# A change to a kernel

A Trainium2 kernel in raw Bass. Each change is traced through the code before it is run; then its result is given, and at the end why.

## The inputs

From the reference program:

~~~python
D_MODEL = 1024
BATCH = 1
SEQ = 2048
DEPTH = 2
DEC_BATCH = 8
DEC_SEQ = 1
PAST_LEN = 2048
PAGE_SIZE = 128
D_MIX = D_MODEL
A_HEADS = 8
A_KV_HEADS = 2
A_HEAD_DIM = 64
A_GROUP = A_HEADS // A_KV_HEADS
A_WIDTH = A_HEADS * A_HEAD_DIM
KV_WIDTH = A_KV_HEADS * A_HEAD_DIM
WINDOW = 128
BLOCK = 128
ROPE_THETA = 10000.0
B_WIDTH = D_MIX // 4
B_HEAD_DIM = 64
B_HEADS = B_WIDTH // B_HEAD_DIM
DECAY_LORA = 32
AAA_LORA = 32
B_SHIFT = 3 * B_WIDTH + DECAY_LORA + AAA_LORA
LNX_EPS = 1e-5 * 8 ** 2
C_WIDTH = D_MIX - A_WIDTH - B_WIDTH
C_BLOCKS = 4
C_BLOCK_DIM = C_WIDTH // C_BLOCKS
CONV_W = 4
LRU_C = 8.0
EPS = 1e-6
IN_SIZES = (A_WIDTH, KV_WIDTH, KV_WIDTH, A_WIDTH, B_SHIFT, B_WIDTH, C_WIDTH, C_WIDTH)
P_IN = sum(IN_SIZES)
IN_OFFSETS = tuple(int(o) for o in np.cumsum(IN_SIZES)[:-1])
B_OFFSETS = (B_WIDTH, 2 * B_WIDTH, 3 * B_WIDTH, 3 * B_WIDTH + DECAY_LORA)
kernel_name = "hymba_swa_rwkv7_rglru_step"
~~~

The reference program's inputs, by name, type and shape:

~~~text
x_prompt: float32 [1, 2048, 1024]
x_sample: float32 [8, 1, 1024]
c_prompt: float32 [1, 1024]
c_sample: float32 [8, 1024]
cache_swa_k: float32 [2, 8, 128, 2, 64]
cache_swa_v: float32 [2, 8, 128, 2, 64]
state_rwkv_shift: float32 [2, 8, 832]
state_rwkv_wkv: float32 [2, 8, 4, 64, 64]
state_lru_conv: float32 [2, 8, 3, 256]
state_lru_h: float32 [2, 8, 256]
norm_pre: float32 [2, 1024]
norm_post: float32 [2, 1024]
w_mod: float32 [2, 1024, 3072]
b_mod: float32 [2, 3072]
w_in: float32 [2, 1024, 2880]
w_out: float32 [2, 1024, 1024]
attn_sinks: float32 [2, 8]
rwkv_mu: float32 [2, 832]
rwkv_w0: float32 [2, 256]
rwkv_w_up: float32 [2, 32, 256]
rwkv_a0: float32 [2, 256]
rwkv_a_up: float32 [2, 32, 256]
rwkv_k_k: float32 [2, 256]
rwkv_k_a: float32 [2, 256]
rwkv_r_k: float32 [2, 4, 64]
rwkv_lnx_w: float32 [2, 256]
rwkv_lnx_b: float32 [2, 256]
lru_conv_w: float32 [2, 4, 256]
lru_conv_b: float32 [2, 256]
lru_gate_a_w: float32 [2, 4, 64, 64]
lru_gate_a_b: float32 [2, 256]
lru_gate_x_w: float32 [2, 4, 64, 64]
lru_gate_x_b: float32 [2, 256]
lru_lambda: float32 [2, 256]
~~~

## The kernel

This version passes the check below. Parts that the changes do not touch are left out, as marked.

~~~python
from contextlib import ExitStack
import numpy as np
import concourse.bass as bass
from concourse import mybir
ALU = mybir.AluOpType
ACT = mybir.ActivationFunctionType
F32 = mybir.dt.float32
BF16 = mybir.dt.bfloat16
AX_X = mybir.AxisListType.X
P = 128
D = 1024
KC = D // P
SEQ = 2048
NT = SEQ // P
DEPTH = 2
B = 8
# ... lines 17 to 20 left out
CH = 64
NCH = P // CH
PAIRS = 2
U = PAIRS * NCH
# ... lines 25 to 28 left out
EPS = 1e-6
# ... lines 30 to 34 left out
PIN = 2880
C_R, C_K, C_V, C_WA, C_KA, C_VA, C_XC, C_Q, C_GB, C_GC, C_GA = (
    0, 256, 512, 768, 832, 960, 1088, 1344, 1856, 2112, 2368)
COLUMNS_IN = {C_VA: 1728, C_XC: 1472, C_Q: 960}
PRM = {}
# ... lines 40 to 53 left out
def DONE(n):
    return n + 2
# ... lines 56 to 98 left out
def AT(step, l):
    steps = next(x for x in (PE_STEPS, ACT_STEPS, DVE_STEPS) if step in x)
    return l * len(steps) + steps.index(step) + 1
DCHUNKS = [(128 * j, 128) for j in range(6)] + [(C_WA, 64), (C_KA, 128)] + [(C_Q + 128 * j, 128) for j in range(4)] + \
    [(C_XC, 128), (C_XC + 128, 128), (C_VA, 128), (C_GB, 128), (C_GB + 128, 128), (C_GC, 128), (C_GC + 128, 128)] + \
    [(C_GA + 128 * j, 128) for j in range(4)]
DGROUPS = ((C_R, 512, (0, 1, 2, 3)), (C_V, 448, (4, 5, 6, 7)), (C_Q, 512, (8, 9, 10, 11)), (C_VA, 384, (14, 12, 13)),
           (C_GB, 512, (15, 16, 17, 18)), (C_GA, 512, (19, 20, 21, 22)))
MODG = 3 * D // 512
MROW, MFOLD = (1, 2, 4, 6, 8, 10), (3, 5, 7, 9, 11, 12)
CG = 32
# ... lines 110 to 112 left out
ROWS = MODG + len(DGROUPS) + 2
# ... lines 114 to 116 left out
def program(nc, d):
    with ExitStack() as ctx:
# ... lines 119 to 122 left out
        Win = sb("w_in", [P, KC, PIN])
# ... lines 124 to 141 left out
        stA = sb("stA", [P, 512])
        stBC = sb("stBC", [P, 2, 4, P])
        qk = sb("qk", [P, 640])
        rope = sb("rope", [P, 64])
        pB = sb("pB", [P, 7, P + 1])
        xs = sb("xs", [P, 7, P])
        yT = sb("yT", [P, KC, P])
# ... lines 149 to 151 left out
        RB = sb("RB", [P, 1024])
        small = sb("small", [P, 64])
# ... lines 154 to 161 left out
        Q = sb("Q", [P, U, CH])
        RH = sb("RH", [P, PAIRS, HD])
        Ub = sb("Ub", [P, PAIRS, HD])
        S = sb("S", [P, 2, PAIRS, HD])
# ... lines 166 to 173 left out
        xsT = sb("xsT", [P, KC, B])
# ... lines 175 to 184 left out
        stB = stBC[:, 0].rearrange("p c t -> p (c t)")
# ... lines 186 to 196 left out
        smp = {k: sem("d_" + k) for k in SAMPLE_SEMS}
        L = {k: sem("l_" + k) for k in (
            "const", "prm", "win", "win_rk", "win_wka", "win_v", "win_gb", "wout", "wmod0", "wmod1", "wmod2", "wmod3", "wmod4", "wmod5", "mod_mm", "modT_mm", "row_mm", "row_out", "act_head", "mod_act", "x2_in", "mod_out", "gpc", "gp_mm", "g0_mm", "g0_out",
            "gp_out", "sp1", "sp2", "sp3", "settled", "padded", "state", "x_in", "rope_in", "xr_in", "y_out",
            "dve_t", "c_in", "dve_x", "pool_t", "pool_x", "pool_w", "act_t", "dve_l", "zeros", "layer_end", "dve_d")}
# ... lines 202 to 216 left out
        pj = view(23 * B, 23, B)
        dx = view(7 * B, 7, B)
        du, dv1, dkr, dkm, da, dw, dgr, dgi, dth, daa = (view(2 * B, 2, B) for _ in range(10))
        dq1, dq2, dkk, dyv, dbv = (view(2 * B) for _ in range(5))
        Vc = RB[:, :].rearrange("p (b c) -> p b c", b=B)
# ... lines 222 to 234 stand in the diff
        ysp = yT[:, 4:6, :].rearrange("p a t -> p (a t)").rearrange("p (k b) -> p k b", b=CG)
        ys = ysp[:, :, 0:B]
        PTd = yT[:, 1, 0:64]
        Pnd = yT[:, 2, 0:64]
        Vnd = yT[:, 3, :]
# ... lines 240 to 243 left out
        wmod = [v.rearrange("p (k c) -> p k c", c=P) for v in (
            RA[:, 0:1024], RA[:, 1024:2048], W1[:, :, :].rearrange("p a b -> p (a b)"),
            W2[:, :, :].rearrange("p a b -> p (a b)"), xr, RB[:, :])]
        flat = lambda v: v.rearrange("p (k c) -> p k c", c=P)
        wnext = [flat(xa[:, :]), hT[:, :, 0, :], flat(RA[:, 0:1024]), flat(KB[:, :, :].rearrange("p a b -> p (a b)")),
                 hT[:, :, 1, :], flat(RB[:, :])]
# ... lines 250 to 254 left out
        def con(name):
            o, n = CST[name]
            return cst[:, o:o + n]
# ... lines 258 to 270 stand in the diff
            sp.sem_inc(L["y_out"], 16)
            sp.sem_inc(L["state"], 16)
# ... lines 273 to 277 left out
            def load_w_in(l):
                for name, col, width in WIN_PIECES:
                    c = COLUMNS_IN[col] if col in COLUMNS_IN else col
                    sp.dma_start(Win[:, :, col:col + width], d["w_in"][l][:, :, c:c + width]).then_inc(L[name], 16)
# ... lines 282 to 284 left out
            sp.dma_start(qk[:, 0:384], d["masks"]).then_inc(L["const"], 16)
            for l in range(DEPTH):
# ... lines 287 to 306 left out
                mixed = l < DEPTH - 1
                if l == 0:
# ... lines 309 to 312 left out
                    sp.dma_start(xsT[:, :, :], d["x_s"]).then_inc(smp["x_s"], 16)
# ... lines 314 to 354 left out
                if mixed:
# ... lines 356 to 358 left out
                    sp.wait_ge(L["modT_mm"], 1 + MODG)
# ... lines 360 to 366 left out
                sp.dma_start(d["vo_s"][l], pj[:, 14, :]).then_inc(smp["stored"], 16)
                sp.dma_start(d["shifto_s"][l], pj[:, 0:7, :]).then_inc(smp["stored"], 16)
# ... lines 369 to 377 left out
            sp.dma_start(d["y_s"], xsT[:, :, :]).then_inc(smp["x_s"], 16)
# ... lines 379 to 383 left out
        def _(pe):
# ... lines 385 to 397 left out
            def column_groups(out, lhs, rhs):
                for k in range(KC):
                    c = CG * (k % 4)
                    last = mm(out[c:c + CG, :], lhs[:, k, :], rhs(k), start=k < 4, stop=k >= 4)
                return last
            for l in range(DEPTH):
                def to_channels(buf, row, out, rows, chunks):
                    pe.wait_ge(L["row_out"], row + 1)
                    for start, width, column in chunks:
                        last = mm(out[0:width, column:column + rows], buf[:, start:start + width],
                                  fold[:, 0:rows], start=True, stop=True)
                    return last
                def mod_channels(g):
                    return to_channels(rowbuf[g % 2], g, M0, 1 + B, [(P * j, P, 9 * (4 * g + j)) for j in range(4)])
                def mod_chunks(*qs):
                    for q in qs:
                        g, j = q // 4, q % 4
                        pe.wait_ge(wmod_in[q % NWM], 64 + (q // NWM + 1) * 16)
                        column_groups(MB[g][:, P * j:P * j + P], cnext, lambda k: wnext[q % NWM][:, k, :])\
                            .then_inc(L["mod_mm"], 1)
                def mod_fold(g):
                    pe.wait_ge(L["mod_act"], MROW[g])
# ... lines 420 to 423 left out
                mixed = l < DEPTH - 1
                if l == 0:
                    pe.wait_ge(L["padded"], 1)
                    pe.wait_ge(L["layer_end"], 1)
                    for q in range(24):
# ... lines 429 to 432 left out
                        column_groups((G0, G1)[g % 2][:, P * j:P * j + P], cpad, lambda k: wmod[q % NWM][:, k, :])\
                            .then_inc(L["mod_mm"], 1)
# ... lines 435 to 440 stand in the diff
                        last = mm((M1 if k < 4 else M2)[:, P * (k % 4):P * (k % 4) + P],
                                  gpc[:, k, 0:1].to_broadcast([P, P]), ident, start=True, stop=True)
                    last.then_inc(L["gp_mm"], 1)
                def x_lo(m):
                    pe.wait_ge(s["xn_ready"], DONE(m))
                    pe.wait_ge(s["rk_out"], BEFORE(m))
                    for k in range(4):
                        last = T(G0[:, P * k:P * k + P], xa[:, P * k:P * k + P])
# ... lines 449 to 454 left out
                def fill_rk(m, H):
                    pe.wait_ge(s["hT_hi"], DONE(m))
                    pe.wait_ge(s["gbc_out"], BEFORE(m))
# ... lines 458 to 460 left out
                def fill_wka(m, H):
                    pe.wait_ge(s["pT1_act"], BEFORE(m))
                    fill(M0, H, C_WA, 320, range(KC)).then_inc(s["wka_mm"], 1)
                def fill_v(m, H):
# ... lines 465 to 469 left out
                    T(M1[0:64, 256:256 + P], wab[:, :]).then_inc(s["waT_mm"], 1)
                    channels(G1[:, P:2 * P], H, C_V + P, P).then_inc(s["v_mm"], 1)
                def front(m):
# ... lines 473 to 475 left out
                    T(M1[:, P:2 * P], xs[:, 5, :]).then_inc(s["vbT_mm"], 1)
# ... lines 477 to 485 left out
                    mm(M2[:, 0:256], ones, tmp, start=True, stop=True).then_inc(s["kksum_mm"], 1)
                def tile(n, b, ahead, next2):
                    H, Hn = hT[:, :, b, :], hT[:, :, 1 - b, :]
                    def filler(i):
                        j, c = i // 2, 256 * (i // 2 % 2)
                        col = (C_GB if b else C_GA) + P * j
# ... lines 492 to 504 left out
                    channels(G1[:, P:2 * P], H, C_XC + P, P).then_inc(s["xv_mm"], 1)
# ... lines 506 to 512 left out
                    mm(G1[:, 0:256], ones, bonv[:, :], start=True, stop=True).then_inc(s["bonus_mm"], 1)
# ... lines 514 to 534 left out
                    fill(G0, H, C_Q, 512, range(7, KC)).then_inc(s["q_mm"], 1)
# ... lines 536 to 560 left out
                    for u in range(U):
                        last = T(M3[:, P * u:P * u + P], BK[:, u, :, :])
                    last.then_inc(s["btT_mm"], 1)
                    pe.wait_ge(s["gates_ready"], DONE(n))
                    pe.wait_ge(s["q_init"], DONE(n))
# ... lines 566 to 571 stand in the diff
                    pe.wait_ge(s["rope_ready"], DONE(n))
                    pe.wait_ge(s["bt_out"], DONE(n))
                    T(M3[:, 0:P], qk[:, 512:640])
                    for k in range(4):
                        last = T(M4[:, P * k:P * k + P], qk[:, P * k:P * k + P])
                    last.then_inc(s["qT_mm"], 1)
                    multiply(3)
                    squares(4)
# ... lines 580 to 589 left out
                    scores(0, M3, M4).then_inc(s["s0_mm"], 1)
# ... lines 591 to 646 left out
                    scores(1, M0, M1).then_inc(s["s1_mm"], 1)
# ... lines 648 to 659 left out
                    probs(0, M3, M4).then_inc(s["pT0_mm"], 1)
                    solve(1)
                    pe.wait_ge(s["pn1"], DONE(n))
                    probs(1, M0, M1).then_inc(s["pT1_mm"], 1)
# ... lines 664 to 672 left out
                    values(1).then_inc(s["pv_mm"], 1)
                    if ahead:
                        fill_rk(n + 1, Hn)
# ... lines 676 to 682 stand in the diff
                        last = T(M3[0:HD, P * u:P * u + P], ytm[:, u, :])
                    last.then_inc(s["ynT_mm"], 1)
                    if ahead:
# ... lines 686 to 693 stand in the diff
                    pe.wait_ge(s["yB_ready"], DONE(n))
                    def project(h, o):
                        for k in range(KC):
                            last = mm(o[:, :], yT[:, k, :], Wout[:, k, 512 * h:512 * h + 512], start=k == 0,
                                      stop=k == KC - 1)
                        return last
                    pe.wait_ge(L["wout"], (l + 1) * 16)
                    project(0, M5).then_inc(s["o0_mm"], 1)
# ... lines 702 to 725 stand in the diff
                if l == 0:
                    x_lo(0)
                    x_hi(0)
# ... lines 729 to 738 left out
                for j in range(4):
                    last = channels(G0[:, P * j:P * j + P], hT[:, :, 0, :], C_GB + P * j, P)
# ... lines 741 to 745 left out
                    tile(l * NT + 2 * i, 0, True, True)
                    tile(l * NT + 2 * i + 1, 1, True, True)
                tile(l * NT + NT - 2, 0, True, False)
# ... lines 749 to 766 stand in the diff
                for k in range(2):
                    for r, o in zip((slice(0, LORA), slice(LORA, 2 * LORA)), (M0, M1)):
# ... lines 769 to 771 left out
                mm(M2[:, 0:16], ones, dq1[:, :], start=True, stop=True).then_inc(smp["pe"], 1)
                pe.wait_ge(smp["dve"], AT("u", l))
                for c in range(2):
                    for r, o in zip(half, (M3, G1)):
# ... lines 776 to 779 left out
                pe.wait_ge(smp["dve"], AT("xs", l))
# ... lines 781 to 786 left out
                mm(M5[:, 64:80], ones, dq2[:, :], start=True, stop=True).then_inc(smp["pe"], 1)
# ... lines 788 to 808 left out
                mm(M0[:, 0:16], ones, dyv[:, :], start=True, stop=True).then_inc(smp["pe"], 1)
                pe.wait_ge(smp["dve"], AT("ysq", l))
                mm(M0[:, 16:32], ones, dq1[:, :], start=True, stop=True).then_inc(smp["pe"], 1)
                pe.wait_ge(smp["dve"], AT("pd", l))
                T(M1[0:8, 64:64 + P], pj[:, 14, :])
                mm(M1[0:8, 0:64], dcon("rowb")[0:64, :], dg64[0:64, :], start=True, stop=True)
                T(M5[:, 0:64], Pd[0:64, 0:P], 64).then_inc(smp["pe"], 1)
                pe.wait_ge(smp["dve"], AT("pt", l))
                mm(M2[:, 0:64], Vnd[0:8, :], Pnd[0:8, :], start=True, stop=False, skip_group_check=True)
                for b in range(B):
                    last = mm(M2[:, 8 * b:8 * b + 8], Vc[:, b, :], PTd[:, 8 * b:8 * b + 8], start=False, stop=True,
                              skip_group_check=True)
                last.then_inc(smp["pe"], 1)
                pe.wait_ge(smp["dve"], AT("ys", l))
                for h in range(2):
# ... lines 824 to 830 stand in the diff
                pe.wait_ge(smp["dve"], AT("osq", l))
                for k in range(KC):
                    last = mm(M4[:, 0:B], one, dsq[:, k, :], start=k == 0, stop=k == KC - 1)
                last.then_inc(smp["pe"], 1)
                if mixed:
                    x_hi((l + 1) * NT)
        @block.scalar
        def _(act):
# ... lines 839 to 842 left out
            def load_small(l):
# ... lines 844 to 846 left out
                o, width = PRM["gxb"]
                for i, r in enumerate(half):
# ... lines 849 to 851 left out
                    act.dma_start(gxs[half[1 - i], :], d["prm"][l, r, o:o + width]).then_inc(L["prm"], 16)
# ... lines 853 to 864 left out
            A(mkprev[:, :, :], qk[:, 0:256].rearrange("p (a b) -> p a b", a=2), ACT.Copy).then_inc(L["act_head"], 1)
            A(mk[:, P:2 * P], qk[:, 256:384], ACT.Copy).then_inc(L["act_head"], 1)
            for l in range(DEPTH):
# ... lines 868 to 886 left out
                def copy_rk(m):
                    act.wait_ge(s["rk_mm"], DONE(m))
                    act.wait_ge(s["carried"], BEFORE(m))
                    A(pB[:, 0:4, 1:P + 1], G0[:, :].rearrange("p (c t) -> p c t", c=4), ACT.Copy).then_inc(s["rk_out"], 1)
                def copy_wka(m):
                    act.wait_ge(s["wka_mm"], DONE(m))
                    A(qk[:, 512:640], M0[:, 64:192], ACT.Copy)
                    A(wab[:, :], M0[:, 0:64], ACT.Copy).then_inc(s["wka_out"], 1)
                    act.wait_ge(s["window_moved"], BEFORE(m))
                    A(Vt[:, 1, :], M0[:, 192:320], ACT.Copy)
                def copy_v(m):
# ... lines 898 to 900 left out
                    A(pB[:, 4:6, 1:P + 1], G1[:, 0:256].rearrange("p (c t) -> p c t", c=2), ACT.Copy).then_inc(s["pB_ready"], 1)
                def low_rank(m):
                    act.wait_ge(s["xs_ready"], DONE(m))
                    A(tw[0:32, :], xs[0:32, 6, :], ACT.Tanh)
                    A(tw[32:64, :], xs[32:64, 6, :], ACT.Copy).then_inc(s["tw_ready"], 1)
                def decays(m):
# ... lines 907 to 917 left out
                    A(kkv, M2[:, 0:256], ACT.Sqrt).then_inc(s["kknorm"], 1)
# ... lines 919 to 922 left out
                mixed = l < DEPTH - 1
                def mod_row(g):
                    act.wait_ge(L["mod_mm"], 24 + 4 * (g + 1))
                    A(mrow[g % 2], MB[g][:, :], ACT.Copy).then_inc(L["mod_act"], 1)
                def mod_copy(g):
                    act.wait_ge(L["modT_mm"], 1 + (g + 1))
                    A(modr[:, 4 * g:4 * g + 4, :], MB[g][:, 0:36].rearrange("p (q b) -> p q b", q=4), ACT.Copy)\
                        .then_inc(L["mod_act"], 1)
                def tile(n, b, ahead, next2):
# ... lines 932 to 934 left out
                    if b == 0:
                        act.wait_ge(s["gbc_out"], BEFORE(n))
# ... lines 937 to 952 left out
                    A(qk[:, 0:512], G0[:, :], ACT.Copy).then_inc(s["q_out"], 1)
# ... lines 954 to 977 left out
                    A(la2, laa, ACT.Square).then_inc(s["lru_exps"], 1)
                    power(3)
                    act.wait_ge(s["qT_mm"], DONE(n))
                    A(kT[:, P:2 * P], M3[:, 0:P], ACT.Copy)
# ... lines 982 to 987 stand in the diff
                    if b == 0:
                        last = A(stBC[:, :, 0:2, :], first, ACT.Copy)
                    else:
                        act.wait_ge(s["o1_mm"], BEFORE(n))
                        last = A(yT[:, 4:6, :], first[:, 1], ACT.Copy)
                        if ahead:
                            last = A(stBC[:, 0, 0:2, :], first[:, 0], ACT.Copy)
                    last.then_inc(s["ga_copied"], 1)
                    power(5)
                    def exps(j, neg, done):
                        act.wait_ge(neg, DONE(n))
                        A(small[:, 40 + 4 * j:44 + 4 * j], small[:, 32 + 4 * j:36 + 4 * j], ACT.Exp)
                        for k in range(4):
                            last = A(Pm[:, j, k, :], Pm[:, j, k, :], ACT.Exp,
                                     bias=small[:, 16 + 4 * j + k:17 + 4 * j + k], scale=SCALE,
                                     accum_out=small[:, 24 + 4 * j + k:25 + 4 * j + k])
# ... lines 1004 to 1013 left out
                    A(PT[:, 0, :, :], M3[:, :].rearrange("p (k q) -> p k q", k=4), ACT.Copy).then_inc(s["pT0_act"], 1)
# ... lines 1015 to 1020 left out
                    else:
                        act.wait_ge(s["gbc_out"], BEFORE(n))
                        A(stBC[:, 1], stBC[:, 1], ACT.Silu).then_inc(s["ga_out"], 1)
# ... lines 1024 to 1026 left out
                    A(PT[:, 0, :, :], M0[:, :].rearrange("p (k q) -> p k q", k=4), ACT.Copy).then_inc(s["pT1_act"], 1)
                    act.wait_ge(s["gbc_mm"], DONE(n))
                    if b == 0:
                        A(stBC[:, 0, 2:4, :], second[:, 0], ACT.Silu).then_inc(s["ga_out"], 1)
# ... lines 1031 to 1035 left out
                    last.then_inc(s["gbc_out"], 1)
                    if next2:
                        act.wait_ge(s["pv_mm"], DONE(n))
                        x_square(n + 2, RB[:, :].rearrange("p (k t) -> p k t", k=KC), 2)
                    if ahead:
                        copy_rk(n + 1)
                    if ahead:
# ... lines 1043 to 1045 left out
                    fused = mixed and not ahead
                    if fused:
                        mod_row(0)
# ... lines 1049 to 1065 stand in the diff
                        mod_row(4)
                        mod_copy(3)
                        mod_row(5)
# ... lines 1069 to 1087 left out
                A(stBC[:, 0], G0[:, :].rearrange("p (c t) -> p c t", c=4), ACT.Copy).then_inc(L["g0_out"], 1)
# ... lines 1089 to 1098 left out
                act.wait_ge(smp["dve"], AT("proj", l))
                A(dsg[:, :, :], pj[:, 15:23, :], ACT.Silu).then_inc(smp["act"], 1)
                act.wait_ge(smp["dve"], AT("xs", l))
# ... lines 1102 to 1111 left out
                A(dkk[:, :], M2[:, 0:16], ACT.Sqrt).then_inc(smp["act"], 1)
# ... lines 1113 to 1128 left out
                A(Pd[0:64, :], M1[0:64, 0:P + 1], ACT.Exp, bias=dm[0:64, 2:3], scale=SCALE,
                  accum_out=dm[0:64, 4:5]).then_inc(smp["act"], 1)
                act.wait_ge(smp["dve"], AT("lru_t", l))
                A(dth[:, :, :], dth[:, :, :], ACT.Sqrt, scale=-1.0).then_inc(smp["act"], 1)
                act.wait_ge(smp["dve"], AT("var", l))
                A(dq2[:, :], dq1[:, :], ACT.Sqrt).then_inc(smp["act"], 1)
# ... lines 1135 to 1141 left out
                A(dr2[:, :], dr1[:, :], ACT.Sqrt).then_inc(smp["act"], 1)
# ... lines 1143 to 1145 left out
        def _(pool):
            for name in POOL_SEMS:
                pool.sem_inc(s[name], TILE_STEPS.get(name, 1))
            tt, ts = nc.gpsimd.tensor_tensor, nc.gpsimd.tensor_scalar
# ... lines 1150 to 1154 left out
            for l in range(DEPTH):
                def x_root(m):
# ... lines 1157 to 1160 left out
                    tt(small[:, 7:8], small[:, 1:2], minus, ALU.pow).then_inc(s["x_root"], 1)
                    xlink.end()
                def tile(n, next2):
# ... lines 1164 to 1172 left out
                    tt(Pm[:, 0], Pm[:, 0], over(small[:, 24:28], 2, 256), ALU.mult).then_inc(s["pn0"], 1)
# ... lines 1174 to 1176 left out
                    tt(Pm[:, 1], Pm[:, 1], over(small[:, 28:32], 2, 256), ALU.mult).then_inc(s["pn1"], 1)
# ... lines 1178 to 1180 left out
                    tt(small[:, 56:60], small[:, 56:60], minus.to_broadcast([P, 4]), ALU.pow).then_inc(s["y_root"], 1)
                    if next2:
                        x_root(n + 2)
                    pool.wait_ge(s["o_squared"], DONE(n))
# ... lines 1185 to 1187 left out
                    tt(small[:, 60:61], small[:, 5:6], minus, ALU.pow).then_inc(s["o_root"], 1)
# ... lines 1189 to 1196 left out
        def _(dve):
            for name in DVE_SEMS:
                dve.sem_inc(s[name], TILE_STEPS.get(name, 1))
            tt, stt, ts = nc.vector.tensor_tensor, nc.vector.scalar_tensor_tensor, nc.vector.tensor_scalar
            cp, red, rcp, ms = nc.vector.tensor_copy, nc.vector.tensor_reduce, nc.vector.reciprocal, nc.vector.memset
            ll = Link(dve, L["dve_l"], DVE_L)
            def pad(v):
                dve.wait_ge(L["act_head"], 1)
                ll(ms(v, 0.0))
                cp(v[:, :, 0:1 + B], cT[:, :, :]).then_inc(L["padded"], 1)
# ... lines 1207 to 1219 left out
            def cleared(l):
# ... lines 1221 to 1228 left out
                cp(mk[:, 0:P], mkprev[:, 0, :]).then_inc(L["zeros"], 1)
                dve.wait_ge(L["zeros"], l + 1)
            def x_mean(m, src=xa[:, :]):
                dve.wait_ge(s["x_root"], DONE(m))
                ts(xa[:, :], src, small[:, 7:8], ROOT_D, ALU.mult, ALU.mult).then_inc(s["xn_ready"], 1)
# ... lines 1234 to 1239 left out
            for l in range(DEPTH):
                if l == 0:
                    x_mean(0)
                    for g in range(MODG):
                        dve.wait_ge(L["mod_mm"], 4 * (g + 1))
                        cp(rowbuf[g % 2], (G0, G1)[g % 2][:, :]).then_inc(L["row_out"], 1)
# ... lines 1246 to 1250 left out
                if l == 0:
                    for k in range(DEPTH):
# ... lines 1253 to 1258 left out
                        ts(spc[:, k, 4, :], spc[:, k, 3, :], 0.0, None, ALU.is_equal).then_inc(L["sp3"], 1)
# ... lines 1260 to 1267 left out
                        ll(ts(spc[:, k, 8, :], spc[:, k, 10, :], 0.0, None, ALU.max))
                        ll(tt(spc[:, k, 8, :], spc[:, k, 8, :], spc[:, k, 6, :], ALU.add))
                        ts(spc[:, k, 11, :], spc[:, k, 8, :], LRU_C, None, ALU.mult)
                        ts(spc[:, k, 9, :], spc[:, k, 8, :], -LRU_C, None, ALU.mult).then_inc(L["sp3"], 1)
                        dve.wait_ge(L["sp3"], 2 * k + 2)
                dve.wait_ge(L["gp_mm"], l + 1)
                ts(gp[:, 0:512], M1[:, :], ROOT_D, None, ALU.mult)
                ts(gp[:, 512:1024], M2[:, :], ROOT_D, None, ALU.mult).then_inc(L["gp_out"], 1)
                mixed = l < DEPTH - 1
                dl.start(l)
# ... lines 1278 to 1293 stand in the diff
                v3 = lambda t: t.rearrange("p (c t) -> p c t", c=2)
                v4 = lambda t: t.rearrange("p (u c) -> p u c", c=CH)
                def token_shift(m):
# ... lines 1297 to 1299 left out
                    tt(xs[:, 0:6, :], pB[:, 0:6, 0:P], pB[:, 0:6, 1:P + 1], ALU.subtract)
                    front(tt(xs[0:64, 6, :], pB[0:64, 6, 0:P], pB[0:64, 6, 1:P + 1], ALU.subtract))
                    front(tt(xs[:, :, :], xs[:, :, :], over(par(l, "mu"), 2, P), ALU.mult))
                    tt(xs[:, 0:6, :], xs[:, 0:6, :], pB[:, 0:6, 1:P + 1], ALU.add)
                    tt(xs[0:64, 6, :], xs[0:64, 6, :], pB[0:64, 6, 1:P + 1], ALU.add).then_inc(s["xs_ready"], 1)
                    dve.wait_ge(s["xs_ready"], DONE(m))
                    cp(pB[:, :, 0:1], pB[:, :, P:P + 1]).then_inc(s["carried"], 1)
# ... lines 1307 to 1311 left out
                    front(nc.vector.tensor_tensor_scan(cum, con("reset"), sgw, 0.0, ALU.mult, ALU.add))
# ... lines 1313 to 1329 left out
                def tile(n, b, ahead, next2):
# ... lines 1331 to 1340 left out
                    for c in range(2):
                        last = ts(lu[:, c, :], xcb[:, c, 0:P], cw[:, c:c + 1], cb[:, c:c + 1], ALU.mult, ALU.add)
# ... lines 1343 to 1346 left out
                                       ALU.mult, ALU.add)
                        link(last)
# ... lines 1349 to 1354 stand in the diff
                    gram = [m[:, :].rearrange("p (u w c) -> p u w c", w=2, c=CH) for m in (M3, M4)]
                    for r, m in zip(half, gram):
                        stt(NW[r, 0], m[lower, :, 0, :], -1.0, over(con("mst")[lower, :], 1, U), ALU.mult, ALU.mult)
                    dve.wait_ge(s["gA_mm"], DONE(n))
                    for r, m in zip(half, (M0, M1)):
                        last = stt(NW[r, 1], m[r, 256:512].rearrange("p (u c) -> p u c", c=CH), -1.0,
                                   over(con("ms")[r, :], 1, U), ALU.mult, ALU.mult)
                    last.then_inc(s["ntn_ready"], 1)
                    dve.wait_ge(s["ntn_ready"], DONE(n))
                    tt(Q[:, :, :], NW[:, 0], over(eye[:, :], 1, U), ALU.add).then_inc(s["q_init"], 1)
# ... lines 1365 to 1391 left out
                    q4 = qk[:, :].rearrange("p (h a f) -> p h a f", a=2, f=HALF)
                    r4 = rot.rearrange("p (h a f) -> p h a f", a=2, f=HALF)
                    tt(r4[:, :, 0, :], q4[:, :, 1, :], over(rope[:, 32:64], 1, 10), ALU.mult)
                    link(tt(r4[:, :, 1, :], q4[:, :, 0, :], over(rope[:, 32:64], 1, 10), ALU.mult))
                    link(tt(qk[:, :].rearrange("p (h f) -> p h f", f=HALF),
                            qk[:, :].rearrange("p (h f) -> p h f", f=HALF), over(rope[:, 0:32], 1, 20), ALU.mult))
                    tt(q4[:, :, 0, :], q4[:, :, 0, :], r4[:, :, 0, :], ALU.subtract)
                    tt(q4[:, :, 1, :], q4[:, :, 1, :], r4[:, :, 1, :], ALU.add).then_inc(s["rope_ready"], 1)
                    product(2)
# ... lines 1401 to 1406 stand in the diff
                    ts(lth[:, :, 0:1], lth[:, :, 0:1], flag[:, 0:1], None, ALU.max)
                    link(tt(la2, lgi, lu, ALU.mult))
                    tt(la2, la2, lth, ALU.mult)
                    link(ms(flag[:, :], 0.0))
# ... lines 1411 to 1420 left out
                    def sinks(j, neg):
# ... lines 1422 to 1424 left out
                        tt(small[:, 32 + 4 * j:36 + 4 * j], sk, m4, ALU.subtract).then_inc(neg, 1)
# ... lines 1426 to 1450 left out
                    for c in range(2):
                        last = nc.vector.tensor_tensor_scan(lh[:, c, :], laa[:, c, :], la2[:, c, :], hcar[:, c:c + 1],
# ... lines 1453 to 1458 stand in the diff
                    maxima(1, 0, M0, M1)
                    link(maxima(1, 1, M0, M1))
# ... lines 1461 to 1466 left out
                    cp(PT[:, 1, :, :], M4[:, :].rearrange("p (k q) -> p k q", k=4)).then_inc(s["pT0_dve"], 1)
                    dve.wait_ge(s["pT1_mm"], DONE(n))
                    dve.wait_ge(s["pv0_mm"], DONE(n))
                    cp(PT[:, 1, :, :], M1[:, :].rearrange("p (k q) -> p k q", k=4)).then_inc(s["pT1_dve"], 1)
# ... lines 1471 to 1481 left out
                    red(small[:, 52:56], Q[:, :, :], AX_X, ALU.add).then_inc(s["y_sums"], 1)
# ... lines 1483 to 1488 left out
                    tt(yT[:, 0:4, :], G1[:, :].rearrange("p (c t) -> p c t", c=4),
                       stBC[:, b], ALU.mult).then_inc(s["yA_ready"], 1)
                    cp(kT[:, 0:P], kT[:, P:2 * P])
                    cp(Vt[:, 0, :], Vt[:, 1, :])
                    cp(mk[:, 0:P], mkprev[:, 1, :]).then_inc(s["window_moved"], 1)
                    dve.wait_ge(s["gbc_out"], DONE(n))
                    tt(yT[:, 6:8, :], yT[:, 6:8, :], lh[:, :, :], ALU.mult).then_inc(s["yC_ready"], 1)
# ... lines 1496 to 1499 left out
                    for h in range(2):
                        last = cp(yb[HD * h:HD * h + HD, :].rearrange("p (u t) -> p u t", t=CH),
                                  M3[0:HD, :].rearrange("p (u k) -> p u k", k=P)[:, :, CH * h:CH * h + CH])
                    link(last)
                    for p in range(PAIRS):
                        last = ts(yb[:, P * p:P * p + P], yb[:, P * p:P * p + P], par(l, "lnw")[:, p:p + 1],
# ... lines 1506 to 1508 left out
                    tt(yT[:, 4:6, :], yT[:, 4:6, :], yb[:, :].rearrange("p (c t) -> p c t", c=2), ALU.mult)\
                        .then_inc(s["yB_ready"], 1)
                    if ahead:
# ... lines 1512 to 1518 stand in the diff
                    dve.wait_ge(L["xr_in"], (n + 1) * 16)
                    tt(ob, ob, xr, ALU.add).then_inc(s["o_ready"], 1)
# ... lines 1521 to 1528 left out
                    tile(l * NT + 2 * i + 1, 1, True, True)
                tile(l * NT + NT - 2, 0, True, False)
# ... lines 1531 to 1545 stand in the diff
                cw, cb = par(l, "cw"), par(l, "cb")
                dl(tt(du[:, :, :], pj[:, 12:14, :], over(cw[:, 6:8], 2, B), ALU.mult))
                for k in range(3):
# ... lines 1549 to 1551 left out
                cp(dcnew[:, :, 0:2, :], dconv[:, :, 1:3, :])
                signal(cp(dcnew[:, :, 2, :], pj[:, 12:14, :]), "u")
                f2 = lambda v: v.rearrange("p c b -> p (c b)")
                dl(tt(dkr[:, :, :], dx[:, 2:4, :], over(par(l, "kk"), 2, B), ALU.mult))
                signal(tt(dq1[:, :], f2(dkr[:, :, :]), f2(dkr[:, :, :]), ALU.mult), "kksq")
# ... lines 1557 to 1631 left out
                if mixed:
                    dve.wait_ge(L["mod_act"], MFOLD[5])
# ... lines 1634 to 1636 left out
                for g in range(KV):
                    r = slice(HD * g, HD * g + HD)
                    last = tt(ys[r, 0:4, :], M2[r, 0:64].rearrange("p (b h) -> p h b", h=8)[:, 4 * g:4 * g + 4, :],
                              dsg[r, 4:8, :], ALU.mult)
                signal(last, "ys")
                if mixed:
# ... lines 1643 to 1649 stand in the diff
                dve.wait_ge(smp["pe"], AT("ossq_mm", l))
                signal(ts(dr1[:, :], M4[:, 0:B], 1.0 / D, EPS, ALU.mult, ALU.add), "oms")
                dve.wait_ge(smp["act"], AT("oroot", l))
                dl(rcp(dr2[:, :], dr2[:, :]))
                dl(tt(dh[:, :, :], dh[:, :, :], over(dr2[:, :], 1, KC), ALU.mult))
# ... lines 1655 to 1657 left out
                tt(xsT[:, :, :], xsT[:, :, :], dh[:, :, :], ALU.add).then_inc(L["layer_end"], 1)
                dve.wait_ge(L["layer_end"], l + 2)
def _lay_out(inp):
# ... lines 1661 to 1712 left out
    reset = np.tile((np.arange(256) % CH != 0).astype(f), (P, 1))
# ... lines 1714 to 1763 left out
~~~

## The check

Each version is built for the chip and then run in the instruction-level simulator with its race detector on. The run must end, and the outputs must be finite and agree with the reference within bounds. A version can fail by a data race, a semaphore race, a deadlock, NaN or inf, wrong values, a read of memory that it has not written, or a refusal by the build. The simulator fills memory that was never written with NaN and refuses most reads of bytes that still belong to an earlier tile.

## Change 1, to the kernel above

~~~diff
--- before.py
+++ after.py
@@ -222,13 +222,13 @@
         dS = W1[:, :, :].rearrange("p a b -> p (a b)")
         dT1 = W2[:, :, :].rearrange("p a b -> p (a b)")
         dSw = hT[:, 0:4, :, :].rearrange("p k w t -> p (k w t)")
-        dsq = stA[:, 0:64].rearrange("p (c b) -> p c b", b=B)
-        dhp = Q[:, :, :].rearrange("p u c -> p (u c)").rearrange("p (k b) -> p k b", b=CG)
+        dsq = stBC[:, 0, 0, 0:64].rearrange("p (c b) -> p c b", b=B)
+        dhp = stBC[:, 0, 2:4, :].rearrange("p a t -> p (a t)").rearrange("p (k b) -> p k b", b=CG)
         dh = dhp[:, :, 0:B]
         dsg = stA[:, 128:192].rearrange("p (c b) -> p c b", b=B)
         drq = stA[:, 192:232].rearrange("p (c b) -> p c b", b=B)
         dtw = stA[:, 232:240]
-        dr1, dr2, dm = stA[:, 240:248], stA[:, 248:256], stA[:, 256:264]
+        dr1, dr2, dm = stBC[:, 0, 0, 64:72], stBC[:, 0, 0, 72:80], stA[:, 256:264]
         Pd = stA[:, 264:393]
         dg64 = stA[:, 393:457]
         cpad, cnext = (v.rearrange("p a t -> p (a t)").rearrange("p (k b) -> p k b", b=CG) for v in (yT[:, 6:8, :], xs[:, 4:6, :]))
@@ -258,13 +258,14 @@
         ident = con("ident")
         ones = con("ones")
         rowbuf = [hT[:, 2 * b:2 * b + 2, :, :].rearrange("p k w t -> p (k w t)") for b in range(2)]
-        srow = [xs[:, 0:4, :].rearrange("p k t -> p (k t)"), qk[:, 0:512]]
+        srow = [xs[:, 0:4, :].rearrange("p k t -> p (k t)"), stA[:, :]]
+        orow = [srow[0], qk[:, 0:512]]
         mrow = [W1[:, 2 * h:2 * h + 2, :].rearrange("p a b -> p (a b)") for h in range(2)]
         PS = {k: ctx.enter_context(nc.psum_tensor(k, [P, 512], F32))
               for k in ("G0", "G1", "M0", "M1", "M2", "M3", "M4", "M5")}
         G0, G1, M0, M1, M2, M3, M4, M5 = PS["G0"], PS["G1"], PS["M0"], PS["M1"], PS["M2"], PS["M3"], PS["M4"], PS["M5"]
         HB = (M5, M2)
-        MB = (M0, M1, G0, M2, M0, M1)
+        MB = (M4, M2, G1, M3, M2, G1)
         block = ctx.enter_context(nc.Block())
         @block.sync
         def _(sp):
@@ -435,6 +436,13 @@
                         if j == 3 and g > 0:
                             mod_channels(g - 1)
                     mod_channels(MODG - 1).then_inc(L["modT_mm"], 1)
+                def sample_rows(g):
+                    col, width, _ = DGROUPS[g]
+                    column_groups((M0, M1)[g % 2][:, 0:width], dhp, lambda k: Win[:, k, col:col + width]).then_inc(L["row_mm"], 1)
+                def sample_channels(g):
+                    first, _, chunks = DGROUPS[g]
+                    return to_channels(srow[g % 2], MODG + l * (ROWS - MODG) + g, G0, B,
+                                       [(DCHUNKS[j][0] - first, DCHUNKS[j][1], B * j) for j in chunks])
                 def post_gain():
                     pe.wait_ge(L["gpc"], l + 1)
                     for k in range(KC):
@@ -566,6 +574,12 @@
                     multiply(1)
                     squares(2)
                     filler(1)
+                    if not ahead:
+                        pe.wait_ge(smp["dve"], AT("sq", l))
+                        for k in range(KC):
+                            last = mm(G1[:, 0:B], con("reset")[:, 1:2].to_broadcast([P, P]), dsq[:, k, :], start=k == 0,
+                                      stop=k == KC - 1)
+                        last.then_inc(smp["pe"], 1)
                     multiply(2)
                     squares(3)
                     filler(2)
@@ -676,7 +690,11 @@
                     fused = mixed and not ahead
                     if fused:
                         pe.wait_ge(L["padded"], 2)
-                        mod_chunks(0, 1, 2, 3, 4, 5)
+                        mod_chunks(0, 1, 2, 3)
+                    if not ahead:
+                        pe.wait_ge(smp["dve"], AT("h", l))
+                        sample_rows(0)
+                        sample_rows(1)
                     pe.wait_ge(s["yn_ready"], DONE(n))
                     pe.sem_inc(L["settled"], 1)
                     for u in range(U):
@@ -686,8 +704,8 @@
                         fill_wka(n + 1, Hn)
                         fill_v(n + 1, Hn)
                     if fused:
-                        mod_chunks(6, 7)
                         mod_fold(0)
+                        mod_chunks(4, 5, 6, 7)
                     pe.wait_ge(s["yC_ready"], DONE(n))
                     pe.wait_ge(s["s_ready"], STEP(n, 2, 2))
                     pe.wait_ge(s["yA_ready"], DONE(n))
@@ -702,24 +720,32 @@
                     if ahead:
                         front(n + 1)
                     else:
-                        pe.wait_ge(smp["dve"], AT("sq", l))
-                        for k in range(KC):
-                            last = mm(M3[:, 0:B], con("reset")[:, 1:2].to_broadcast([P, P]), dsq[:, k, :], start=k == 0,
-                                      stop=k == KC - 1)
-                        last.then_inc(smp["pe"], 1)
+                        pe.wait_ge(s["gbc_out"], DONE(n))
+                        sample_channels(0)
+                        sample_rows(2)
+                        sample_channels(1)
+                        sample_rows(3)
                     if fused:
-                        pe.wait_ge(s["gbc_out"], DONE(n))
                         mod_chunks(8, 9, 10, 11)
                         mod_fold(1)
-                        mod_chunks(12, 13)
+                        pe.wait_ge(L["mod_act"], MFOLD[0])
                     project(1, M4).then_inc(s["o1_mm"], 1)
+                    if not ahead:
+                        sample_channels(2)
+                        sample_rows(4)
+                        sample_channels(3)
+                        sample_rows(5)
                     if fused:
-                        mod_chunks(14, 15)
+                        mod_chunks(12, 13, 14, 15)
                         mod_fold(2)
-                        pe.wait_ge(L["mod_act"], MFOLD[0])
+                    if not ahead:
+                        sample_channels(4)
+                        sample_channels(5).then_inc(smp["pe"], 1)
+                    if fused:
+                        pe.wait_ge(L["mod_act"], MFOLD[1])
                         mod_chunks(16, 17, 18, 19)
                         mod_fold(3)
-                        pe.wait_ge(L["mod_act"], MFOLD[1])
+                        pe.wait_ge(L["mod_act"], MFOLD[2])
                         mod_chunks(20, 21, 22, 23)
                         mod_fold(4)
                         mod_fold(5)
@@ -749,18 +775,6 @@
                 tile(l * NT + NT - 1, 1, False, False)
                 one = con("reset")[:, 1:2].to_broadcast([P, P])
                 pe.wait_ge(s["o1_mm"], BEFORE((l + 1) * NT))
-                pe.wait_ge(smp["dve"], AT("h", l))
-                def proj_channels(g):
-                    first, _, chunks = DGROUPS[g]
-                    return to_channels(srow[g % 2], MODG + l * (ROWS - MODG) + g, M1, B, [(DCHUNKS[j][0] - first, DCHUNKS[j][1], B * j) for j in chunks])
-                for g, (col, width, _) in enumerate(DGROUPS):
-                    if mixed and g == 1:
-                        pe.wait_ge(L["mod_act"], MFOLD[5])
-                    column_groups((G1, G0)[g % 2][:, 0:width], dhp, lambda k: Win[:, k, col:col + width])\
-                        .then_inc(L["row_mm"], 1)
-                    if g > 0:
-                        proj_channels(g - 1)
-                proj_channels(len(DGROUPS) - 1).then_inc(smp["pe"], 1)
                 pe.wait_ge(smp["dve"], AT("proj", l))
                 mm(M5[:, 0:5 * B], dcon("perm"), pj[:, 7:12, :], start=True, stop=True).then_inc(smp["pe"], 1)
                 pe.wait_ge(smp["act"], AT("tw", l))
@@ -824,7 +838,7 @@
                     column_groups((G0, G1)[h], ysp, lambda k: Wout[:, k, 512 * h:512 * h + 512])\
                         .then_inc(L["row_mm"], 1)
                 for h in range(2):
-                    last = to_channels(srow[h], MODG + l * (ROWS - MODG) + len(DGROUPS) + h, M3, B, [(P * j, P, B * (4 * h + j)) for j in range(4)])
+                    last = to_channels(orow[h], MODG + l * (ROWS - MODG) + len(DGROUPS) + h, M3, B, [(P * j, P, B * (4 * h + j)) for j in range(4)])
                 last.then_inc(smp["pe"], 1)
                 if mixed:
                     x_lo((l + 1) * NT)
@@ -982,6 +996,9 @@
                     A(qT[:, :, :], M4[:, :].rearrange("p (c t) -> p c t", c=4), ACT.Copy).then_inc(s["qT_ready"], 1)
                     act.wait_ge(s["lru_t"], DONE(n))
                     A(lth, lth, ACT.Sqrt).then_inc(s["lru_root"], 1)
+                    if not ahead:
+                        act.wait_ge(smp["dve"], AT("ms", l))
+                        A(dr2[:, :], dr1[:, :], ACT.Sqrt).then_inc(smp["act"], 1)
                     power(4)
                     act.wait_ge(s["ga_mm"], DONE(n))
                     first, second = (o[:, :].rearrange("p (j w t) -> p w j t", j=2, w=2) for o in (G1, G0))
@@ -1049,17 +1066,14 @@
                         mod_row(1)
                         mod_copy(0)
                     act.wait_ge(s["o0_mm"], DONE(n))
-                    A(RB[:, 0:512] if ahead else stB, M5[:, :], ACT.Square, accum_out=small[:, 3:4])
+                    A(RB[:, 0:512] if ahead else qk[:, 0:512], M5[:, :], ACT.Square, accum_out=small[:, 3:4])
                     if ahead:
                         decays(n + 1)
-                    else:
-                        act.wait_ge(smp["dve"], AT("ms", l))
-                        A(dr2[:, :], dr1[:, :], ACT.Sqrt).then_inc(smp["act"], 1)
                     if fused:
                         mod_row(2)
                         mod_copy(1)
                     act.wait_ge(s["o1_mm"], DONE(n))
-                    A(RB[:, 512:1024] if ahead else qk[:, 0:512], M4[:, :], ACT.Square, accum_out=small[:, 4:5]).then_inc(s["o_squared"], 1)
+                    A(RB[:, 512:1024] if ahead else yT[:, 0:4, :].rearrange("p k t -> p (k t)"), M4[:, :], ACT.Square, accum_out=small[:, 4:5]).then_inc(s["o_squared"], 1)
                     if fused:
                         mod_row(3)
                         mod_copy(2)
@@ -1278,16 +1292,16 @@
                 def signal(ins, step):
                     ins.then_inc(smp["dve"], 1)
                     dve.wait_ge(smp["dve"], AT(step, l))
-                def sample_input():
-                    dl(ms(dhp, 0.0))
-                    signal(tt(dsq[:, :, :], xsT[:, :, :], xsT[:, :, :], ALU.mult), "sq")
-                    dve.wait_ge(smp["pe"], AT("ssq_mm", l))
-                    signal(ts(dr1[:, :], M3[:, 0:B], 1.0 / D, EPS, ALU.mult, ALU.add), "ms")
+                def sample_scaled():
                     dve.wait_ge(smp["act"], AT("root", l))
                     dl(rcp(dr2[:, :], dr2[:, :]))
                     dl(tt(dh[:, :, :], xsT[:, :, :], over(dr2[:, :], 1, KC), ALU.mult))
                     dl(tt(dh[:, :, :], dh[:, :, :], gs[:, :, 1:1 + B], ALU.mult))
                     signal(tt(dh[:, :, :], dh[:, :, :], mod[:, 0:8, 1:1 + B], ALU.add), "h")
+                def copy_rows():
+                    for g, (_, width, _) in enumerate(DGROUPS):
+                        dve.wait_ge(L["row_mm"], l * (ROWS - MODG) + (g + 1))
+                        cp(srow[g % 2][:, 0:width], (M0, M1)[g % 2][:, 0:width]).then_inc(L["row_out"], 1)
                 xsk = xs[:, 2:4, :].rearrange("p c t -> p (c t)")
                 xsr = xs[:, 0:2, :].rearrange("p c t -> p (c t)")
                 xsv = xs[:, 4:6, :].rearrange("p c t -> p (c t)")
@@ -1349,6 +1363,9 @@
                     cp(xcb[:, :, 0:3], xcb[:, :, P:P + 3]).then_inc(s["conv_ready"], 1)
                     dve.wait_ge(s["bonus_mm"], DONE(n))
                     tt(bonv[:, :], G1[:, 0:256], xsv, ALU.mult).then_inc(s["bonus_out"], 1)
+                    if not ahead:
+                        dl(ms(dhp, 0.0))
+                        signal(tt(dsq[:, :, :], xsT[:, :, :], xsT[:, :, :], ALU.mult), "sq")
                     dve.wait_ge(s["o_ready"], BEFORE(n))
                     dve.wait_ge(s["gB_mm"], DONE(n))
                     lower, upper = half
@@ -1401,6 +1418,9 @@
                     power_T(3)
                     dve.wait_ge(s["lru_exps"], DONE(n))
                     stt(lth, la2, 1.0, lth, ALU.add, ALU.mult).then_inc(s["lru_t"], 1)
+                    if not ahead:
+                        dve.wait_ge(smp["pe"], AT("ssq_mm", l))
+                        signal(ts(dr1[:, :], G1[:, 0:B], 1.0 / D, EPS, ALU.mult, ALU.add), "ms")
                     product(3)
                     power_T(4)
                     dve.wait_ge(s["lru_root"], DONE(n))
@@ -1453,6 +1473,8 @@
                                                             ALU.mult, ALU.add)
                     link(last)
                     cp(hcar[:, :].unsqueeze(2), lh[:, :, P - 1:P])
+                    if not ahead:
+                        sample_scaled()
                     if mixed and not ahead:
                         pad(cnext)
                     dve.wait_ge(s["s1_mm"], DONE(n))
@@ -1512,7 +1534,7 @@
                         token_shift(n + 1)
                         operands(n + 1)
                     else:
-                        sample_input()
+                        copy_rows()
                     dve.wait_ge(s["o_root"], DONE(n))
                     stt(ob[:, 0:512], M5[:, :], small[:, 60:61], gp[:, 0:512], ALU.mult, ALU.mult)
                     link(stt(ob[:, 512:1024], M4[:, :], small[:, 60:61], gp[:, 512:1024], ALU.mult, ALU.mult))
@@ -1531,15 +1553,12 @@
                 tile(l * NT + NT - 1, 1, False, False)
                 dve.wait_ge(s["o_ready"], BEFORE((l + 1) * NT))
                 dl(ms(ysp, 0.0))
-                for g, (_, width, _) in enumerate(DGROUPS):
-                    dve.wait_ge(L["row_mm"], l * (ROWS - MODG) + (g + 1))
-                    cp(srow[g % 2][:, 0:width], (G1, G0)[g % 2][:, 0:width]).then_inc(L["row_out"], 1)
                 dve.wait_ge(smp["in_small"], (l + 1) * 64)
                 dve.wait_ge(smp["pe"], AT("proj_mm", l))
                 dl(ms(pj[:, 6, :], 0.0))
-                cp(pj[0:64, 6, :], M1[0:64, 6 * B:7 * B])
-                cp(pj[:, 0:6, :], M1[:, 0:6 * B].rearrange("p (c b) -> p c b", b=B))
-                signal(cp(pj[:, 7:23, :], M1[:, 7 * B:23 * B].rearrange("p (c b) -> p c b", b=B)), "proj")
+                cp(pj[0:64, 6, :], G0[0:64, 6 * B:7 * B])
+                cp(pj[:, 0:6, :], G0[:, 0:6 * B].rearrange("p (c b) -> p c b", b=B))
+                signal(cp(pj[:, 7:23, :], G0[:, 7 * B:23 * B].rearrange("p (c b) -> p c b", b=B)), "proj")
                 dl(tt(dx[:, :, :], dshift[:, :, :], pj[:, 0:7, :], ALU.subtract))
                 dl(tt(dx[:, :, :], dx[:, :, :], over(par(l, "mu"), 2, B), ALU.mult))
                 signal(tt(dx[:, :, :], dx[:, :, :], pj[:, 0:7, :], ALU.add), "xs")
@@ -1643,7 +1662,7 @@
                     x_mean((l + 1) * NT)
                 for h in range(2):
                     dve.wait_ge(L["row_mm"], l * (ROWS - MODG) + (len(DGROUPS) + h + 1))
-                    cp(srow[h], (G0, G1)[h][:, :]).then_inc(L["row_out"], 1)
+                    cp(orow[h], (G0, G1)[h][:, :]).then_inc(L["row_out"], 1)
                 dve.wait_ge(smp["pe"], AT("o_mm", l))
                 dl(cp(dh[:, :, :], M3[:, 0:64].rearrange("p (c b) -> p c b", b=B)))
                 signal(tt(dsq[:, :, :], dh[:, :, :], dh[:, :, :], ALU.mult), "osq")
~~~

### Trace

1. The hunks in order.
- 222: `dsq`, `dr1`, `dr2` move from `stA` to `stBC[:, 0, 0, 0:80]`; `dhp` from `Q` to `stBC[:, 0, 2:4, :]`.
- 258: `srow[1]` becomes `stA`; new `orow`; `MB` becomes (M4, M2, G1, M3, M2, G1).
- 435: `sample_rows` (M0/M1, `row_mm`), `sample_channels` (G0, waits `row_out`).
- 566: the sum-of-squares matmul moves after `filler(1)`, into `G1[:, 0:8]`.
- 676, 686, 702: `mod_chunks` and `mod_fold` reordered; sample projection inside the last tile; `MFOLD` waits shifted.
- 749: old projection loop removed, with waits on "h" and `MFOLD[5]`.
- 824, 1643: output rows use `orow`.
- 982, 1049: ACT root moved earlier; Square scratch goes to `qk[:, 0:512]` and `yT[:, 0:4]`.
- 1278 to 1512: DVE `sample_input` split into memset with "sq", "ms", `sample_scaled`; `copy_rows` added.
- 1531: `pj` is read from G0.

2. Counters. `MODG` = 3072 // 512 = 6, `ROWS` = 14, so 8 rows a layer. In layer 0 `copy_rows` waits `row_mm` ≥ 1..6. `row_out` stands at 6 after the head, and `sample_channels(g)` waits ≥ 6+g+1 = 7..12. Layer 1 waits `row_mm` 9..14 and `row_out` 15..20. The step order on each `smp` semaphore is unchanged: DVE sq, ms, h, proj; PE ssq_mm, proj_mm; ACT root first. The `AT` numbers still match.

3. Ping-pong of M0/M1 and `srow`. `sample_rows(2)` overwrites M0 after `sample_channels(0)` has waited `row_out` ≥ 7, the copy out of M0. The copy for g = 2 overwrites `srow[0]` after `row_mm` ≥ 3, incremented by a matmul behind `sample_channels(0)`. The Trainium skill, "PSUM — Partial Sum Buffer", states that matmuls start and complete in program order, so that read has finished. The same holds up to g = 5. `sample_rows(0)` and `(1)` overwrite M0/M1 after the probability copies; `values(1)` consumes `PT`, and its waits are left out.

4. Cycle on the sq, ssq_mm, ms, root, h chain? DVE signals "sq" after `bonus_out`, ahead of `q_init`, which PE awaits earlier. PE's ssq follows `squares(2)`; DVE waits for it after `power_T(3)` and `lru_t`. `power_T(3)` would pair with `squares(3)`, which PE issues after ssq, so ssq is already behind it. ACT waits "ms" after `lru_root`; DVE issues "ms" before its `lru_root` wait, needing only `ssq_mm`. "h" precedes `maxima(1, ...)`, long before PE waits for it. The chain runs forward.

5. Cycle in the fused tail of layer 0? PE order: chunks 0-3, rows 0/1, ynT, fold 0 (`mod_act` ≥ 1), chunks 4-7, project 0, chunks 8-11, fold 1 (≥ 2), wait 3, project 1, chunks 12-15, fold 2 (≥ 4), wait 5, and so on. ACT order: row0, row1, copy0, Square 0, row2, copy1, Square 1, row3, copy2, row4, copy3, row5. Row2 needs chunks 8-11, copy1 needs fold 1, both issued before project 1. DVE `copy_rows` follows `yB_ready` and precedes the `o_root` wait; PE's rows 4 and 5 need no `o_root`. PE reaches every increment that ACT and DVE need.

6. Banks of `MB`. `mod_copy(g)` reads `MB[g][:, 0:36]`, so the fold lands in `MB[g]` (its body is left out). M4: project 1 waits `MFOLD[0]` = 3, the copy out of M4. G1 for g = 2 is written after `yA_ready`, the last attention read of G1. M3 for g = 3 is written after `yB_ready`. M2 for g = 4 waits `MFOLD[1]` = 5, G1 for g = 5 waits `MFOLD[2]` = 7. Each reuse has its wait. The removed `MFOLD[5]` wait guarded M1; now G1 is `MB[5]`, and line 776 writes G1 after `AT("u")`. The lines deciding that order are partly left out.

7. G1 for the sum of squares. `filler(i)` fills the gate banks that ACT reads as `first, second = (G1, G0)`, `first` under `ga_mm`. For i = 0, 1: j = 0, c = 0. For i = 2, 3: j = 1, c = 256. With `ahead` false the next-tile half w = 0 (columns 0:128) is not copied, so columns 0:8 hold nothing needed. Does DVE's read of `G1[:, 0:B]` for "ms" overlap `filler(2)` or `filler(3)` writing G1? DVE reads after `power_T(3)`. PE issues `filler(2)` straight after `squares(3)`, with no printed wait on "ms". If `filler(2)` targets G1, this is a bank conflict. A `start=True` in ssq between fillers 0 and 1 would also clear bits of an open group. The filler's bank lines (492 to 504) are left out; the point stays open.

8. New home of `dhp`, `dsq`, `dr1`, `dr2` in `stBC[:, 0]`. The last tile n has b = 1, and tile n-1 has b = 0.
- Tile n-1, ACT writes `stBC[:, :, 0:2]` and later `stBC[:, 0, 2:4]` with Silu; DVE reads `stBC[:, 0]` for `yA_ready(n-1)`, after a gate wait.
- Tile n, DVE `ms(dhp, 0.0)` and the `dsq` write follow `bonus_mm(n)`. PE issued that matmul after project of tile n-1, which waited `yA_ready`. The overwrite follows the read.
- Tile n, ACT writes `stBC[:, 0, 0:2]` only `if ahead`; the printed write to `stBC[:, 0, 2:4]` is under `b == 0`. Lines 1031 to 1035, the b = 1 branch, are left out.
- DVE reads `stBC[:, b]` = `stBC[:, 1]` in tile n, a disjoint range.
- The old Square scratch `stB` was moved off this region.
`dhp` is 2 × 128 = 256 columns = 8 × 32, fully zeroed before "h".

9. Later use. After "osq", `dh`, `dsq` and `dr` are used until `layer_end`. Next layer, ACT copies G0 into `stBC[:, 0]` for `g0_out`. Its waits (lines 1069 to 1087, 729 to 738) are left out; `mod` and `gs` for the new layer and the shared G0 of the output rows put it near `layer_end`, which is not proven here.

10. Square scratch. `qk[:, 0:512]` was last read by the `qT_mm` transposes, awaited on ACT. Its next writer is `cp(orow[1], ...)`, behind DVE's `o_root` wait, which follows `o_squared`, a later ACT instruction. `yT[:, 0:4]` is written after `o1_mm`, when both projections have read it. `PTd`, `Pnd`, `Vnd` are written after `o_ready`. Both scratch writes are ordered.

11. `srow[1]` = `stA`, `srow[0]` = `xs[:, 0:4]`, written after `yB_ready(n)`. In-tile views of `stA` are left out. `dsg`, `Pd`, `dg64` are written after "proj", which waits `proj_mm`, the last read of `srow`. `xsT` is now read earlier; layer 0 loads it under `smp["x_s"]`, and no printed line shows a DVE wait on it. G0 is overwritten only after `gbc_out(n)`; `first_mm` clears bits and leaves the earlier chunks' data, and `pj[64:128, 6]` is zeroed.

12. Weighing. No printed line gives a certain fault. Counters agree, no cycle appears, and every reused `MB` bank has its wait. The open points are possible races only: first the G1 read against the fillers, then the `g0_out` copy, then `xsT`. The riskiest traced access is project 1 over `MB[0]` in M4, closed by `pe.wait_ge(L["mod_act"], MFOLD[0])`. The forecast is a pass, with a data race as the likeliest alternative.

Verdict before the run: it passes the check (chance of passing: 57 in 100).

### Result

The version failed with a data race.

~~~text
PsumBankConflict: PSUM bank conflict (core 0): DVE READ(G1) and the earlier PE WRITE(G1) both use PSUM bank 1, partitions 0-31, and nothing orders them: the earlier instruction is PE instruction #6251 and engine DVE is only synchronized with PE instructions through #6247.
Prior Instruction I-2389 :  PE Matmult out=[dt.float32@G1_set+384:[[512, 128], [1, 128]]] in=[dt.float32@hT_set+896:[[2048, 128], [1, 128]], dt.float32@w_in_set+10624:[[23040, 128], [1, 128]]] start_tensor_calc=False stop_tensor_calc=False tile_size=(128, 128) tile_position=(0, 0) 
Current Instruction I-8095 : DVE TensorScalarPtr wait:S[d_pe]>=1 out=[dt.float32@stBC_set+64:[[1024, 128], [1, 8]]] in=[dt.float32@G1_set:[[512, 128], [1, 8]], 0.0009765625, 0.000001] op0=AluOpType.mult reverse0=False op1=AluOpType.add reverse1=False apply_transpose=False is_tensor_scalar_addr=False is_scalar_tensor_tensor=False is_tensor_tensor_scan=False negate_second_output=False  update:S[d_dve]++1
~~~

## Trying a fix

Step 7 found this fault and left it open. The current instruction is DVE's "ms" read of `G1[:, 0:B]`; the prior one, PE #6251, writes `G1` at column 384, within `filler(2)`. The ordering DVE has reaches only #6247, and no wait holds `filler(2)` back.

~~~diff
--- before.py
+++ after.py
@@ -583,4 +583,6 @@
                     multiply(2)
                     squares(3)
+                    if not ahead:
+                        pe.wait_ge(smp["dve"], AT("ms", l))
                     filler(2)
                     pe.wait_ge(s["rope_ready"], DONE(n))
~~~

PE now starts `filler(2)` only after the "ms" read, so this and every later filler write of G1 is ordered. A cycle is unlikely: before "ms", DVE needs `product(2)`, `power_T(3)` and `lru_exps`, whose PE work likely precedes the wait, and ACT raises `lru_exps` before it waits for `qT_mm`. No count changes. Faults hidden behind this one remain possible, chiefly the `stBC` copy at the layer boundary and the uses of `stA`. Chance of passing: 66 in 100.

The patched version passed the check.

The run confirms that the added wait orders the "ms" read before the conflicting write; the patched version was not run on a chip. It cures the fault and keeps the early sum of squares. The body of `filler` is left out, but the message's operands narrow the writer down. The offset 10624 in `w_in` is 3 * 2880 + 1984, and 1984 is `C_GB + P`, so k = 3 and j = 1, which means i is 2 or 3. That the call is `filler(2)` and not `filler(3)` is inferred; the added wait stands before `filler(2)`, so it covers both if `filler(3)` follows, as step 7 assumes. The message also says that nothing orders the two accesses. In the last tile, PE now waits for DVE to pass `lru_t` and "ms" before `filler(2)`.

## Why change 1 failed

The rule is stated in the Trainium skill, "PSUM — Partial Sum Buffer": two engines on one bank and quadrant collide even at disjoint columns, giving status 1004 and wrong read data. A chip would be harmed whenever the two accesses overlap in time (not run). Before the change the sum went to M3, after the fillers and after DVE had finished with that bank's `yB_ready` data.

The trace in hindsight. Step 7 named the exact pair: "If `filler(2)` targets G1, this is a bank conflict", and then left it: "the point stays open". The printed code pointed to the answer, though the filler's bank lines are left out. `first, second = (... for o in (G1, G0))` views each bank as (j w t) with j=2, and ACT copies `first` after `ga_mm`, just behind `power(4)`. That copy takes both j halves, so G1 columns from 256 on have to be filled by then. The filler calls in that stretch with c = 256 are i = 2 and 3, which makes a G1 write by `filler(2)` likely.

Step 7 also erred in placing the sum of squares "between fillers 0 and 1": the diff issues it after `filler(1)`, as step 1 says. Step 4's claim that `power_T(3)` pairs with `squares(3)` already placed DVE's read beside `filler(2)`. Step 12 then ranked "project 1 over `MB[0]` in M4" as the riskiest traced access, although that one had a wait and `filler(2)` had no printed one on "ms". The patched version leaves the other two open points, the `g0_out` copy and `xsT`, unchanged, and it passed.

To carry over. When a change places a small matmul result in unused columns of a PSUM bank that TensorE is still filling, list every TensorE write to that bank up to the first wait on the reader's signal. Disjoint columns in the same bank and quadrant give no protection. The same rule holds for any two of TensorE, VectorE and ScalarE on one bank and quadrant, two reads included.
